# A change to a kernel

A Trainium2 kernel in Tile. Each change is traced through the code before it is run; then its result is given, and at the end why.

## The inputs

From the reference program:

~~~python
D_MODEL = 1024
BATCH = 1
SEQ = 512
DEPTH = 1
EPS = 1e-6
POOL_WINDOWS = (2, 4, 8, 16)
POOL_GROUPS = 4
POOL_WIDTH = D_MODEL // 2
POOL_GROUP_DIM = POOL_WIDTH // POOL_GROUPS
DN_HEADS = 8
DN_HEAD_DIM = 128
DN_WIDTH = DN_HEADS * DN_HEAD_DIM
CONV_WIDTH = 4
CHUNK = 64
PEER_HEADS = 8
N_KEYS = 128
N_EXPERTS = N_KEYS * N_KEYS
PEER_TOPK = 16
PEER_HALF = 128
PEER_QUERY_DIM = 2 * PEER_HALF
PEER_BLOCK = 64
SPLIT_POINTS = (
    POOL_WIDTH,
    POOL_WIDTH + 3 * DN_WIDTH,
    POOL_WIDTH + 4 * DN_WIDTH,
    POOL_WIDTH + 4 * DN_WIDTH + DN_HEADS,
    POOL_WIDTH + 4 * DN_WIDTH + 2 * DN_HEADS,
    POOL_WIDTH + 4 * DN_WIDTH + 2 * DN_HEADS + D_MODEL,
)
IN_COLS = POOL_WIDTH + 4 * DN_WIDTH + 2 * DN_HEADS + 2 * D_MODEL
SSD_HEADS = 16
SSD_HEAD_DIM = 64
SSD_INNER = SSD_HEADS * SSD_HEAD_DIM
SSD_GROUPS = 2
SSD_STATE = 128
SSD_CONV = 4
SSD_SCAN_CHUNK = CHUNK
CONV_DIM = SSD_INNER + 2 * SSD_GROUPS * SSD_STATE
SB_HEADS = 16
SB_HEAD_DIM = 64
SB_BLOCK = 128
def setup_inputs(seed=0):
    out = dict(first_inputs(seed))
    for name, value in second_inputs(seed + 1).items():
        if name != "x":
            out[name + "_2"] = value
    return out
def setup_inputs(seed=0):
    import zlib
    import numpy as np
    out = dict(_drawn_inputs(seed))
    spreads = {}
    factors = {'b_gate_2': 8.0, 'conv_b_2': 3.309}
    for name, (base, spread) in spreads.items():
        noise = np.random.default_rng([zlib.crc32(name.encode()), seed]).standard_normal(out[name].shape)
        drawn = base * np.exp(spread * noise) if base else spread * noise
        out[name] = __import__('jax').numpy.asarray(drawn.astype(out[name].dtype))
    for name, factor in factors.items():
        out[name] = (out[name] * factor).astype(out[name].dtype)
    return out
~~~

## The kernel

This version passes the check below. Parts that the changes do not touch are left out, as marked.

~~~python
# ... lines 1 to 3 stand in the diff
import concourse.tile as tile
from concourse import mybir
F32 = mybir.dt.float32
F32R = mybir.dt.float32r
BF = mybir.dt.bfloat16
I32 = mybir.dt.int32
U32 = mybir.dt.uint32
AF = mybir.ActivationFunctionType
OP = mybir.AluOpType
AX = mybir.AxisListType
PSUM = bass.MemoryType.PSUM
DRAM = bass.MemoryType.DRAM
EPS = 1e-6
S, D = 512, 1024
NT = 4
H1 = 8
TOPK = 16
WINS = (2, 4, 8, 16)
PAIRS = [(a, min(16, 16 // (a + 1))) for a in range(16)]
NCAND = sum(n for _, n in PAIRS)
V_MIX, V_PS, V_CW, V_DNN, V_FFN, V_NPRE = 0, 8, 12, 108, 109, 117
V_CW2, V_CB2, V_BG2, V_SSDN, V_N = 125, 173, 185, 201, 209
R_AL, R_DTB, R_AL2, R_DTB2, R_DSK, R_INV, R_IOTA, R_N = 0, 8, 16, 32, 48, 64, 128, 256
B_FFN, B_FIN, B_POST = 0, 1024, 2048
class K:
    def __init__(self, tc, ctx, a, plan=None):
        self.tc, self.nc, self.ctx, self.a = tc, tc.nc, ctx, a
        self.n = 0
        self.plan, self.rec = plan, []
        self.fetched, self.parts, self.cur = {}, {}, 0
        self.t, self.bg, self.nest = 0.0, [], False
# ... lines 35 to 41 stand in the diff
    def dump(self, name, ap):
        if name in self.a:
            self.nc.sync.dma_start(out=self.a[name], in_=ap)
    def spawn(self, gen, delay=0.0, slack=1.5):
        task = [gen, self.t + delay, slack]
        self.bg.append(task)
        return task
    def step(self, task):
        try:
            d = next(task[0])
        except StopIteration:
            self.bg.remove(task)
            return False
        task[1] = max(task[1], self.t - task[2]) + d
        return True
    def pump(self):
        if self.nest:
            return
        self.nest = True
        for task in list(self.bg):
            while task[1] <= self.t and self.step(task):
                pass
        self.nest = False
    def drain(self, task):
        nested, self.nest = self.nest, True
        while task in self.bg:
            if task[1] > self.t and not nested:
                self.t = task[1]
                for o in list(self.bg):
                    if o is not task:
                        while o[1] <= self.t and self.step(o):
                            pass
            if task in self.bg:
                self.step(task)
        self.nest = nested
    def until(self, cond):
        while not cond():
            self.t = max(self.t, min(o[1] for o in self.bg))
            self.pump()
    def mm(self, ps, l, r, **kw):
        n = 1
        for d in r.shape[1:]:
            n *= d
        self.nc.tensor.matmul(ps, l, r, **kw)
        self.t += max(n, 64) * (4 if r.dtype == F32 else 1) / 2400
    def tr(self, ps, src, ident):
        self.nc.tensor.transpose(ps, src, ident)
        self.t += 0.11
    def rsqrt(self, pool, out, v, tag):
        nc = self.nc
        shp = list(v.shape)
        t = pool.tile(shp, F32, name=self.nm("rt"), tag=tag, bufs=2)
        nc.vector.tensor_scalar(out.bitcast(I32), v.bitcast(I32), 1, None, op0=OP.logical_shift_right)
        nc.vector.tensor_scalar(out.bitcast(I32), out.bitcast(I32), -1, 0x5F3759DF, op0=OP.mult, op1=OP.add)
        for _ in range(3):
            nc.vector.tensor_tensor(t, out, out, OP.mult)
            nc.vector.scalar_tensor_tensor(out=t, in0=t, scalar=-0.5, in1=v, op0=OP.mult, op1=OP.mult)
            nc.vector.scalar_tensor_tensor(out=out, in0=t, scalar=1.5, in1=out, op0=OP.add, op1=OP.mult)
    def split(self, src, hi, lo, scale=None):
        nc = self.nc
        if scale is None:
            nc.scalar.copy(hi, src)
            nc.vector.tensor_tensor(lo, src, hi.bitcast(F32), OP.subtract)
        else:
# ... lines 106 to 121 stand in the diff
        self.fetched[i] = raw
    def part(self, i):
        if i in self.parts or i >= len(self.plan):
# ... lines 125 to 141 stand in the diff
        self.cur += 1
        self.rec.append((name, idx))
        if self.plan is None:
            self.plan_ = self.rec
            self.plan = self.rec
            self.part(i)
            self.plan = None
        else:
# ... lines 150 to 160 stand in the diff
            c = src.shape[1]
            return h.rearrange("p (c w) -> p c w", c=c), l.rearrange("p (c w) -> p c w", c=c)
        return h, l
    def mm3(self, ps, terms, mid=None):
        n = 3 * len(terms)
        i = 0
        for (lh, ll, rh, rl) in terms:
            for l, r in ((lh, rh), (lh, rl), (ll, rh)):
                self.mm(ps, l, r, start=(i == 0), stop=(i == n - 1))
                i += 1
            if i % 6 == 0:
                self.pump()
            if mid and i == n // 2:
                mid()
    def proj_feat(self, name, idxs, act, consume, bufs=2, mid=None):
        ah, al = act
        j = 0
        for i in idxs:
            h, l = self.slab(name, i)
            kc, w = h.shape[1], h.shape[2]
            for jj in range(w // 128):
                ps = self.pmm.tile([128, 512], F32, name=self.nm("pf"), tag="mm", bufs=bufs)
                sl = slice(jj * 128, jj * 128 + 128)
                self.mm3(ps, [(h[:, c, sl], l[:, c, sl], ah[:, c, :], al[:, c, :]) for c in range(kc)], mid)
                if jj == w // 128 - 1:
                    self.ahead()
                consume(j, ps)
                j += 1
    def proj_tok(self, name, i, act, consume, tag=("mm", 2)):
        ah, al = act
        pst = [self.pmm.tile([128, 2, 256], F32, name=self.nm("pt"), tag=tag[0], bufs=tag[1])
               for _ in range(2)]
        for hf in range(2):
            h, l = self.slab(name, i, hf)
            for t in range(NT):
                sl = slice(t * 128, t * 128 + 128)
                for c in range(4):
                    lh, ll = ah[:, 4 * hf + c, sl], al[:, 4 * hf + c, sl]
                    for k, (x, y) in enumerate(((lh, h), (lh, l), (ll, h))):
                        self.mm(pst[t // 2][:, t % 2, :], x, y[:, c, :],
                                start=(hf == 0 and c == 0 and k == 0 and t % 2 == 0),
                                stop=(hf == 1 and c == 3 and k == 2 and t % 2 == 1),
                                skip_group_check=True)
                self.pump()
                if t == NT - 1:
                    self.ahead()
                if hf == 1 and t % 2 == 1:
                    consume(t - 1, pst[t // 2])
    def norm_feat(self, src, rs, wcol, dh, dl, tag="tp"):
        nc = self.nc
        for t in range(NT):
            nc.vector.tensor_scalar(src[:, t, :], src[:, t, :], rs[:, t:t + 1], None, op0=OP.mult)
        self.feat(src, dh, dl, lambda c: self.vec[:, wcol + c:wcol + c + 1])
    def feat(self, src, dh, dl, scale, pool=None):
        nc = self.nc
        for c in range(8):
            ps = (pool or self.pmm).tile([128, 512], F32, name=self.nm("tp"), tag="tp", bufs=2)
            for t in range(NT):
                self.tr(ps[:, t * 128:(t + 1) * 128], src[:, t, c * 128:(c + 1) * 128], self.ident)
            self.split(ps, dh[:, c, :], dl[:, c, :], scale(c))
    def sumsq_rs(self, src, rs, div, junk):
        nc = self.nc
        ss = self.sm.tile([128, NT], F32, name=self.nm("ss"), tag="ss4", bufs=2)
        for t in range(NT):
            nc.scalar.activation(junk, src[:, t, :], AF.Square, accum_out=ss[:, t:t + 1])
        v = self.sm.tile([128, NT], F32, name=self.nm("vv"), tag="vv4", bufs=2)
        nc.vector.tensor_scalar(v, ss, 1.0 / div, EPS, op0=OP.mult, op1=OP.add)
        self.rsqrt(self.sm, rs, v, "rt4")
    def softplus(self, pool, out, x, tag):
        nc = self.nc
        shp = list(x.shape)
        def T():
            return pool.tile(shp, F32, name=self.nm("sp"), tag=tag + str(T.k), bufs=1)
        T.k = 0
        ab = T(); T.k = 1
        e = T(); T.k = 2
        s = T(); T.k = 3
        s2 = T(); T.k = 4
        q = T()
        nc.scalar.activation(ab, x, AF.Abs)
        nc.scalar.activation(e, ab, AF.Exp, scale=-1.0)
        nc.vector.tensor_scalar(s, e, 2.0, None, op0=OP.add)
        nc.vector.reciprocal(s, s)
        nc.vector.tensor_tensor(s, s, e, OP.mult)
        nc.vector.tensor_tensor(s2, s, s, OP.mult)
        nc.vector.tensor_scalar(q, s2, 2.0 / 15, 2.0 / 13, op0=OP.mult, op1=OP.add)
        for k in (11, 9, 7, 5, 3, 1):
            nc.vector.tensor_tensor(q, q, s2, OP.mult)
            nc.vector.tensor_scalar(q, q, 2.0 / k, None, op0=OP.add)
        nc.vector.tensor_tensor(q, q, s, OP.mult)
        nc.vector.scalar_tensor_tensor(out=out, in0=x, scalar=0.0, in1=q, op0=OP.max, op1=OP.add)
    def consts(self):
        nc, a = self.nc, self.a
        self.ctx.enter_context(self.tc.manual_schedule())
        cp = self.ctx.enter_context(self.tc.tile_pool(name="consts", bufs=1))
        self.cp = cp
        self.ident = cp.tile([128, 128], F32, name="ident")
        self.triu = cp.tile([128, 128], F32, name="triu")
        self.vec = cp.tile([128, V_N], F32, name="vec")
        self.row = cp.tile([128, R_IOTA], F32, name="row")
        nc.sync.dma_start(out=self.ident, in_=a["c_ident"])
        nc.sync.dma_start(out=self.vec, in_=a["vec"])
# ... lines 263 to 269 stand in the diff
        nc.vector.memset(self.ones, 1.0)
        self.identb = cp.tile([128, 128], BF, name="identb")
        nc.vector.tensor_copy(self.identb, self.ident)
        self.mnegb = cp.tile([128, 128], BF, name="mnegb")
        nc.vector.tensor_copy(self.mnegb, masks[:, 0:128])
        self.triur = cp.tile([128, 128], F32R, name="triur")
        nc.vector.tensor_copy(self.triur, self.triu)
        self.msb = cp.tile([128, 128], BF, name="msb")
        nc.vector.tensor_copy(self.msb, masks[:, 128:256])
        self.hbg = cp.tile([128, 16], F32, name="hbg")
        nc.vector.tensor_scalar(self.hbg, self.vec[:, V_BG2:V_BG2 + 16], 0.5, None, op0=OP.mult)
        self.big = self.ctx.enter_context(self.tc.tile_pool(name="big", bufs=1))
    def block1(self):
        with self.tc.tile_pool(name="block1sm", bufs=1) as self.sm:
            self.block1_()
    def block1_(self):
        nc, a, tc = self.nc, self.a, self.tc
        vec = self.vec
        with ExitStack() as ctx:
            big = self.big
            self.pmm = ctx.enter_context(tc.tile_pool(name="b1ps", bufs=1, space=PSUM))
            self.wk = ctx.enter_context(tc.tile_pool(name="b1wk", bufs=1))
            self.dr = ctx.enter_context(tc.tile_pool(name="b1dr", bufs=1, space=DRAM))
            big_tile = lambda n, dt, tag: big.tile([128, 8, 512], dt, name=n, tag=tag)
            xnh, xnl = big_tile("xnh", F32R, "A"), big_tile("xnl", F32R, "B")
            x_t = big.tile([128, NT, D], F32, name="x_t", tag="C")
            for t in range(NT):
                nc.sync.dma_start(out=x_t[:, t, :], in_=a["x"][t * 128:(t + 1) * 128, :])
            junk = big.tile([128, D], F32, name="junk0", tag="D")
            rs = self.sm.tile([128, NT], F32, name="rs1")
            self.sumsq_rs(x_t, rs, D, junk)
            self.norm_feat(x_t, rs, V_MIX, xnh, xnl)
            xn = (xnh, xnl)
            w3 = self.wk.tile([128, 528], F32, name="w3", tag="sg", bufs=4)
            w3r = self.wk.tile([128, 2, 264], F32R, name="w3r", tag="sg", bufs=4)
            ws = w3[:, :128].rearrange("p (c w) -> p c w", c=8)
            nc.sync.dma_start(out=ws, in_=a["w_ba"])
            wsh, wsl = (w3r[:, i, :128].rearrange("p (c w) -> p c w", c=8) for i in range(2))
            self.split(ws, wsh, wsl)
            pba = self.pmm.tile([128, NT, 16], F32, name="pba", tag="tp", bufs=2)
            for t in range(NT):
                sl = slice(t * 128, t * 128 + 128)
                self.mm3(pba[:, t, :], [(xnh[:, c, sl], xnl[:, c, sl], wsh[:, c, :], wsl[:, c, :])
                                        for c in range(8)])
            sm = self.sm
            sh = [128, NT, H1]
            self.dn = {"rq": sm.tile(sh, F32, name="rq")}
            ba = self.spawn(self.decay_rates(pba), 1.0)
            merged = big_tile("merged", F32, "C")
            G0 = self.delta_tiles(0)
            self.delta_qk(0, G0, xn)
            self.drain(ba)
            zs = big_tile("zs", F32, "E")
            bg0 = self.spawn(self.delta_bg(0, G0, zs), 1.0)
            self.delta_v(0, G0, xn)
            def put_z(j, ps):
                nc.scalar.activation(zs[:, j, :], ps, AF.Silu)
                self.zdone = j + 1
            self.zdone = 0
            self.proj_feat("w_in_t", range(28, 36), xn, put_z)
            NG = 4
            sgs = []
            def gate_b(i):
                sg = self.wk.tile([128, 528], F32, name=self.nm("sgb"), tag="sg", bufs=NG)[:, :512]
                def put_g(j, ps):
                    nc.scalar.activation(sg, ps, AF.Tanh, scale=0.5)
                self.proj_feat("w_in_t", [44 + i], xn, put_g)
                sgs.append(sg)
            self.pool_in(xn)
            self.drain(bg0)
            G1 = self.delta_tiles(1)
            self.delta_qk(1, G1, xn)
            bg1 = self.spawn(self.delta_bg(1, G1, zs), 1.0)
            self.delta_v(1, G1, xn)
            self.pool_up(xn, merged)
            for i in range(NG):
                gate_b(i)
            self.drain(bg1)
            ofh, ofl = big_tile("ofh", F32R, "F"), big_tile("ofl", F32R, "G")
            for h in range(H1):
# ... lines 350 to 352 left out
            h_out = big.tile([128, NT, D], F32, name="h_out", tag="E")
            for t in range(NT):
                nc.sync.dma_start(out=h_out[:, t, :], in_=a["x"][t * 128:(t + 1) * 128, :])
            mh, ml = big_tile("mh", F32R, "H"), big_tile("ml", F32R, "D")
# ... lines 357 to 412 left out
    def conv(self, f, ps, base, nf, out_ap, bias=None):
# ... lines 414 to 421 left out
        kw = {} if bias is None else dict(bias=bias)
        nc.scalar.activation(out_ap, y if len(out_ap.shape) == 2 else y.rearrange("p (n t) -> p n t", n=NT),
                             AF.Silu, **kw)
    def pool_in(self, xn):
        nc, a, vec = self.nc, self.a, self.vec
        wk = self.wk
        pw = wk.tile([128, 4, 128], F32, name="pw", tag="pw")
        nc.sync.dma_start(out=pw, in_=a["pool_w_t"])
        yhl = self.big.tile([128, 2, 4, 512], F32R, name="yhl", tag="D")
        yh, yl = self.yhl = yhl[:, 0], yhl[:, 1]
        def put_x():
            def f(gi, ps):
# ... lines 434 to 441 left out
                while d < win:
# ... lines 443 to 453 left out
                def late():
                    yield 4.7
                    py = self.pmm.tile([128, 512], F32, name=self.nm("py"), tag="tp", bufs=2)
                    self.mm(py, pw[:, gi, :], p, start=True, stop=True)
                    self.split(py, yh[:, gi, :], yl[:, gi, :], vec[:, V_PS + gi:V_PS + gi + 1])
# ... lines 459 to 462 left out
        nc, wk = self.nc, self.wk
# ... lines 464 to 493 left out
        nc, wk, sm, dn = self.nc, self.wk, self.sm, self.dn
# ... lines 495 to 536 left out
        nc, wk = self.nc, self.wk
# ... lines 538 to 552 left out
    def delta_bg(self, gi, g, zs):
        nc, wk, sm, dn = self.nc, self.wk, self.sm, self.dn
# ... lines 555 to 560 left out
        for hh in range(HG):
# ... lines 562 to 565 left out
            DTs.append(DT)
# ... lines 567 to 660 left out
        while g["v"] < HG:
# ... lines 662 to 675 left out
                R = wk.tile([128, 512], F32, name=self.nm("R"), tag="R", bufs=1).rearrange("p (h d) -> p h d", h=HG)
                for hh in range(HG):
                    nc.vector.scalar_tensor_tensor(out=R[:, hh, :], in0=pk[:, hh, :],
                                                   scalar=dn["neg"][:, n, h0 + hh:h0 + hh + 1], in1=vs[:, n, hh, :],
                                                   op0=OP.mult, op1=OP.add)
                nc.vector.tensor_tensor(vs[:, n], pq, b4(dn["eg"]), OP.mult)
                yield 2.0
            pt = bank("ptr")
            for hh in range(HG):
                self.mm(pt[:, hh, :], U[:, hh, n, :], R[:, hh, :], start=True, stop=True)
            if n < NT - 1:
                yield 0.5
            w = wk.tile([128, 512], F32, name=self.nm("w"), tag="w", bufs=1).rearrange("p (h d) -> p h d", h=HG)
            nc.vector.tensor_tensor(w, pt, cc[:, n, :, None].to_broadcast([128, HG, 128]), OP.mult)
            if n < NT - 1:
                wd = wk.tile([128, 512], F32, name=self.nm("wd"), tag="wd", bufs=1).rearrange("p (h d) -> p h d", h=HG)
                nc.vector.tensor_tensor(wd, w, b4(dn["edl"]), OP.mult)
                yield 1.8
                pS = bank("pS")
                for hh in range(HG):
                    self.mm(pS[:, hh, :], kt[:, n, hh, :], wd[:, hh, :], start=True, stop=True)
                if n:
                    for hh in range(HG):
                        nc.vector.scalar_tensor_tensor(out=St[:, hh, :], in0=St[:, hh, :],
                                                       scalar=dn["egl"][:, n, h0 + hh:h0 + hh + 1], in1=pS[:, hh, :],
                                                       op0=OP.mult, op1=OP.add)
                else:
                    nc.vector.tensor_copy(St, pS)
            else:
                yield 1.5
            po = bank("po")
            for hh in range(HG):
                self.mm(po[:, hh, :], AT[:, hh, n, :], w[:, hh, :], start=True, stop=True)
            od = vs[:, n]
            if n:
                nc.vector.tensor_tensor(od, od, po, OP.add)
            else:
                nc.vector.tensor_copy(od, po)
            jk = wk.tile([128, HG, 128], F32, name=self.nm("jk"), tag="cy", bufs=5)
            nc.vector.tensor_tensor(jk, od, od, OP.mult)
            nc.vector.tensor_reduce(out=so[:, n, :], in_=jk, axis=AX.X, op=OP.add)
            yield 1.8
        rq = dn["rq"][:, :, h0:h0 + HG]
        s2 = sm.tile(sh, F32, name=self.nm("s2o"), tag="s2o", bufs=2)
        nc.vector.scalar_tensor_tensor(out=s2, in0=rq, scalar=1.0 / 128, in1=rq, op0=OP.mult, op1=OP.mult)
        nc.vector.tensor_tensor(so, so, s2, OP.mult)
        nc.vector.tensor_scalar(so, so, 1.0 / 128, EPS, op0=OP.mult, op1=OP.add)
        ro = sm.tile(sh, F32, name=self.nm("ro"), tag="ro", bufs=2)
        self.rsqrt(sm, ro, so, "rto")
        nc.vector.scalar_tensor_tensor(out=ro, in0=rq, scalar=128.0 ** -0.5, in1=ro, op0=OP.mult, op1=OP.mult)
        for hh in range(HG):
            nc.vector.tensor_tensor(vs[:, :, hh, :], vs[:, :, hh, :],
                                    ro[:, :, hh:hh + 1].to_broadcast([128, NT, 128]), OP.mult)
        while self.zdone < h0 + HG:
            yield 2.0
        yield 3.0
        for hh in range(HG):
            ps = self.pmm.tile([128, 512], F32, name=self.nm("tpo"), tag="sc", bufs=4)
            for t in range(NT):
                self.tr(ps[:, t * 128:(t + 1) * 128], vs[:, t, hh, :], self.ident)
            nc.vector.scalar_tensor_tensor(out=zs[:, h0 + hh, :], in0=ps, scalar=self.vec[:, V_DNN:V_DNN + 1],
                                           in1=zs[:, h0 + hh, :], op0=OP.mult, op1=OP.mult)
        yield 0.1
    def peer(self):
        with self.tc.tile_pool(name="peersm", bufs=1) as self.sm:
            self.peer_()
    def peer_(self):
        nc, a, tc, sm, big = self.nc, self.a, self.tc, self.sm, self.big
        h = self.h
        NE = 128
        ND = S - 128
        with ExitStack() as ctx:
            wk = self.wk = ctx.enter_context(tc.tile_pool(name="pwk", bufs=1))
            dr = ctx.enter_context(tc.tile_pool(name="pdr", bufs=1, space=DRAM))
            Gd = dr.tile([ND // 32, 128, 128, 32], F32, name="Gd")
            Ad = dr.tile([NE // 4, 128, 4, ND], F32, name="Ad")
            pmain = ctx.enter_context(tc.tile_pool(name="pps", bufs=1, space=PSUM))
            self.pmm = pmain
            ctx2 = ExitStack()
            self.ptp = ctx2.enter_context(tc.tile_pool(name="pps1", bufs=1, space=PSUM))
# ... lines 756 to 762 stand in the diff
            self.sumsq_rs(h, rs, D, hn[:, 3, :])
            for t in range(NT):
                nc.vector.tensor_scalar(hn[:, t, :], h[:, t, :], rs[:, t:t + 1], None, op0=OP.mult)
            hnh = big.tile([128, 8, 512], F32R, name="hnh", tag="F")
            hnl = big.tile([128, 8, 512], F32R, name="hnl", tag="G")
            self.feat(hn, hnh, hnl, lambda c: self.vec[:, V_FFN + c:V_FFN + c + 1], self.ptp)
            nc.vector.tensor_tensor(hn[:, 0, :], hn[:, 0, :], wf, OP.mult)
            kt = big.tile([128, 2, H1, 128], F32, name="kt", tag="C")
            keys = [kt[:, i] for i in range(2)]
            nc.sync.dma_start(out=keys[0], in_=a["keys1"])
            nc.sync.dma_start(out=keys[1], in_=a["keys2"])
            vi = hn[:, 1:3, :].rearrange("p a (t r f h k) -> p (a t) r f h k", t=2, r=2, f=2, h=H1)
            tile = lambda n, k: wk.tile([128, 512], F32, name=self.nm(n), tag=f"oh{k}", bufs=2)
            self.rv = vi[:, :, 0]
            self.rix = vi[:, :, 1].bitcast(U32)
            def select(hh, q):
                yield 1.5
                sc = []
                for hf in range(2):
                    ps = self.ptp.tile([128, NT, 128], F32, name=self.nm("psc"), tag="tp", bufs=2)
                    for t in range(NT):
                        self.mm(ps[:, t, :], q[hf][:, t * 128:(t + 1) * 128], keys[hf][:, hh, :],
                                start=True, stop=True)
                    sc.append(tile("sc", 2 + hf).rearrange("p (t k) -> p t k", t=NT))
                    nc.scalar.copy(sc[hf], ps)
                yield 2.0
                for t in range(NT):
                    for hf in range(2):
                        self.top16(sc[hf][:, t, :], wk.tile([128, 128], F32, name=self.nm("sc2"), tag="sc2", bufs=2),
                                   self.rv[:, t, hf, hh, :], self.rix[:, t, hf, hh, :])
                        yield 1.0
            def put_q(j, ps):
                q.append(tile("q", j % 2))
                nc.scalar.copy(q[j], ps)
                if j % 2:
                    self.sel = self.spawn(select(j // 2, q[j - 1:]))
            q = []
            self.proj_feat("w_q_t", range(16), (hnh, hnl), put_q)
            def chain():
                while self.sel in self.bg:
                    yield 1.0
                yield from self.route(0)
                gather.append(self.spawn(self.gather(hn), slack=30.0))
                for t in (1, 2, 3):
                    yield from self.route(t)
                    yield from self.gates(t, Gd)
            gather = []
            routing = self.spawn(chain())
            def down(i):
                wh, wl = self.slab("down_t", i)
                ps = pmain.tile([128, 512], F32, name=self.nm("pa"), tag="mm", bufs=2)
                self.mm3(ps[:, :ND], [(wh[:, c, :], wl[:, c, :], hnh[:, c, 128:], hnl[:, c, 128:])
                                      for c in range(8)])
# ... lines 816 to 832 stand in the diff
                nc.sync.dma_start(out=dst, in_=Gd[:, :, 4 * ib:4 * ib + 4, :].rearrange("b j i t -> j b i t"))
            def load_s(ib):
                if 4 * ib < n0:
                    nc.sync.dma_start(out=ar[:, ib % 2], in_=Ad[ib])
                    load_g(gr[:, ib % 2], ib)
            def weigh(act, g):
                w = wk.tile([128, 512], F32, name=self.nm("wr"), tag="oh1", bufs=2)[:, :ND]
                wh = wk.tile([128, 512], F32R, name=self.nm("wrh"), tag="oh0", bufs=2)[:, :ND]
                wl = wk.tile([128, 512], F32R, name=self.nm("wrl"), tag="oh2", bufs=2)[:, :ND]
                b3 = lambda t_: t_.rearrange("p (b t) -> p b t", t=32)
                nc.vector.tensor_tensor(b3(w), b3(act), g, OP.mult)
                nc.scalar.copy(wh, w)
                nc.vector.tensor_tensor(wl, w, wh.bitcast(F32), OP.subtract)
                return wh, wl
            self.nup = 0
            def up(i, whl):
                uh, ul = self.slab("up_t", i)
                wh, wl = whl
                for t in range(3):
                    sl = slice(t * 128, t * 128 + 128)
                    for k, (l, r) in enumerate(((wh, uh), (wh, ul), (wl, uh))):
                        for f in range(2):
# ... lines 855 to 866 stand in the diff
                    gf[ib] = wk.tile([128, ND // 32, 4, 32], F32, name=self.nm("gf"), tag="st", bufs=2)
                    load_g(gf[ib], ib)
            load_f(n0 // 4)
            si, fresh = 0, []
            def staged():
                nonlocal si
                i = si
                si += 1
                r = weigh(ar[:, (i // 4) % 2, i % 4, :], gr[:, (i // 4) % 2, :, i % 4, :])
                if i % 4 == 3:
                    load_s(i // 4 + 2)
                return i, r
            pend = [staged()]
            done = 0
            for i in range(n0, NE):
                if i % 4 == 0:
                    load_f(i // 4 + 1)
                ps = down(i)
                at = wk.tile([128, ND], F32, name=self.nm("at"), tag="eq", bufs=2)
                nc.scalar.activation(at, ps, AF.Gelu)
                pend.append((i, weigh(at, gf[i // 4][:, :, i % 4, :])))
                up(*pend.pop(0))
                while si < n0 and si * (NE - n0) < (i - n0 + 1) * n0:
                    pend.append(staged())
                    up(*pend.pop(0))
            while si < n0:
                pend.append(staged())
                up(*pend.pop(0))
            for p in pend:
                up(*p)
            self.drain(gather[0])
            self.l_dve = lambda i: False
            for t in range(3):
                nc.vector.tensor_tensor(h[:, t + 1, :].rearrange("p (f d) -> p f d", f=2),
                                        h[:, t + 1, :].rearrange("p (f d) -> p f d", f=2), ys[t], OP.add)
            self.dump("d_hy", h)
    def top16(self, src, tmp, vo, io):
        nc = self.nc
        nc.vector.max(out=vo[:, 0:8], in_=src)
        nc.vector.max_index(out=io[:, 0:8], in_max=vo[:, 0:8], in_values=src)
        nc.vector.match_replace(out=tmp, in_to_replace=vo[:, 0:8], in_values=src, imm_value=-3e38)
        nc.vector.max(out=vo[:, 8:16], in_=tmp)
        nc.vector.max_index(out=io[:, 8:16], in_max=vo[:, 8:16], in_values=tmp)
    def route(self, t):
        nc, wk = self.nc, self.wk
        W = lambda n, shp, dt=F32, b=1: wk.tile(shp, dt, name=self.nm(n), tag=n, bufs=b)
        v, ix = self.rv[:, t], self.rix[:, t]
        xf = W("rxf", [128, 2, H1, 16])
        nc.vector.tensor_copy(xf, ix)
        nc.vector.tensor_scalar(xf[:, 0], xf[:, 0], 128.0, None, op0=OP.mult)
        cand = W("cand", [128, H1, NCAND])
        cidx = W("cidx", [128, H1, NCAND])
        for eng, src, dst in ((nc.vector, v, cand), (nc.gpsimd, xf, cidx)):
            o = 0
            for a_ in range(5):
                nb = PAIRS[a_][1]
                eng.tensor_tensor(dst[:, :, o:o + nb], src[:, 1, :, 0:nb],
                                  src[:, 0, :, a_:a_ + 1].to_broadcast([128, H1, nb]), OP.add)
                o += nb
            d = dst[:, :, o:o + 6].rearrange("p h (a b) -> p h a b", a=3)
            eng.tensor_tensor(d[:, :, :, 0], src[:, 0, :, 5:8], src[:, 1, :, 0:1].to_broadcast([128, H1, 3]), OP.add)
            eng.tensor_tensor(d[:, :, :, 1], src[:, 0, :, 5:8], src[:, 1, :, 1:2].to_broadcast([128, H1, 3]), OP.add)
            o += 6
            eng.tensor_tensor(dst[:, :, o:o + 8], src[:, 0, :, 8:16], src[:, 1, :, 0:1].to_broadcast([128, H1, 8]),
                              OP.add)
        yield 2.0
        tv = W("tv", [128, H1, 16])
        pos = W("pos", [128, H1, 16], U32)
        ct = W("ct", [128, 2, NCAND])
        for h in range(H1):
            self.top16(cand[:, h, :], ct[:, h % 2, :], tv[:, h, :], pos[:, h, :])
            yield 1.0
        gate = W(f"gate{t == 0}", [128, H1, 16])
        s8 = [128, H1, 16]
        nc.vector.tensor_tensor(gate, tv, tv[:, :, 0:1].to_broadcast(s8), OP.subtract)
        pf = W("pf", [128, H1, 16])
        nc.vector.tensor_copy(pf, pos)
        ef = W("ef", [128, H1, 16])
        for h in range(H1):
            for k in range(16):
# ... lines 947 to 964 left out
        nc, wk = self.nc, self.wk
# ... lines 966 to 1021 left out
    def gather(self, hn):
        nc, a, wk = self.nc, self.a, self.wk
        eid, gate = self.eid0
        h = self.h
        ru = self.big.tile([128, 4, D], F32, name="ringu", tag="A")
        rv = self.big.tile([128, 4, D], F32, name="ringv", tag="B")
# ... lines 1028 to 1030 left out
        for hh in range(H1 + 1):
            for k in range(16):
                if hh < H1:
                    items.append((0, 16 * hh + k))
                if hh:
                    items.append((1, 16 * (hh - 1) + k))
        AH = 5
        pos = [0, 0]
        def fetch(n):
            if n < len(items):
                kind, s = items[n]
                nc.gpsimd.indirect_dma_start(
                    out=(ru, rv)[kind][:, s % 4, :], out_offset=None, in_=a[("down", "up")[kind]],
                    in_offset=bass.IndirectOffsetOnAxis(ap=eid[:, s:s + 1], axis=0))
        for n in range(3):
            fetch(n)
        yield 5.0
        for n, (kind, s) in enumerate(items):
            fetch(n + 3)
            if kind == 0:
                nc.vector.scalar_tensor_tensor(out=hn[:, 3, :], in0=ru[:, s % 4, :], scalar=1.0, in1=hn[:, 0, :],
# ... lines 1052 to 1060 left out
    def decay(self, pd, gh, gl, col, nb, out):
# ... lines 1062 to 1064 left out
        for n in range(NT):
            for i, g in enumerate((gh, gl)):
                self.mm(pd[:, n, :], g[:, n, col:col + 1].to_broadcast([128, 128]), self.triur,
                                 start=False, stop=bool(i), skip_group_check=True)
        for n in range(NT):
            nc.scalar.activation(out[:, n, :], pd[:, n, :], AF.Exp, bias=nb[:, n, col:col + 1])
    def block2(self):
        with self.tc.tile_pool(name="block2sm", bufs=1) as self.sm:
            self.block2_()
    def block2_(self):
# ... lines 1075 to 1077 left out
        TK = lambda n, tag, dt=F32: big.tile([128, NT, D], dt, name=n, tag=tag)
        with ExitStack() as ctx:
            wk = self.wk = ctx.enter_context(tc.tile_pool(name="swk", bufs=1))
            self.pmm = ctx.enter_context(tc.tile_pool(name="sps", bufs=1, space=PSUM))
# ... lines 1082 to 1085 left out
            xt, zt, yt, vt, og = TK("xt", "D"), TK("zt", "A"), TK("yt", "B"), TK("v2t", "H"), B8("og", "C")
# ... lines 1087 to 1098 left out
            def put_xs(f, ps):
                nonlocal late
# ... lines 1101 to 1118 left out
            yfh, yfl = B8("yfh", "D", F32R), B8("yfl", "A", F32R)
# ... lines 1120 to 1127 left out
        with ExitStack() as ctx:
            wk = self.wk = ctx.enter_context(tc.tile_pool(name="bwk", bufs=1))
            self.pmm = ctx.enter_context(tc.tile_pool(name="bps", bufs=1, space=PSUM))
            oh, ol = B8("oh2", "D", F32R), B8("ol2", "A", F32R)
# ... lines 1132 to 1149 left out
            def filler(f, which, mid):
                if f < 8:
                    qk_slab(f, which, mid)
                else:
                    i = len(sgs)
                    sgs.append(self.gate2(xn, 44 + i, 8 + i, mid, AF.Identity))
# ... lines 1156 to 1176 left out
            while len(sgs) < NG:
                sgs.append(self.gate2(xn, 44 + len(sgs), 8 + len(sgs)))
            for i in range(8):
                if i >= NG:
                    sgs.append(self.gate2(xn, 44 + i, 8 + i))
# ... lines 1182 to 1187 left out
        with ExitStack() as ctx:
            wk = self.wk = ctx.enter_context(tc.tile_pool(name="cwk", bufs=1))
            self.pmm = ctx.enter_context(tc.tile_pool(name="cps", bufs=1, space=PSUM))
            out = TK("out2", "F")
            wpost = wk.tile([128, D], F32, name="wpost", tag="wpost")
            nc.sync.dma_start(out=wpost, in_=a["brow"][:, B_POST:B_POST + D].to_broadcast([128, D]))
# ... lines 1194 to 1196 left out
            def put_o(i):
                def f(t, ps):
# ... lines 1199 to 1207 left out
                    nc.vector.tensor_scalar(s1, s1, 1.0 / D, EPS, op0=OP.mult, op1=OP.add)
# ... lines 1209 to 1217 left out
    def norms2(self, xnh, xnl, xs):
        nc, a, sm, wk, h = self.nc, self.a, self.sm, self.wk, self.h
        wf = wk.tile([128, D], F32, name="wfin", tag="cbs")
        nc.sync.dma_start(out=wf, in_=a["brow"][:, B_FIN:B_FIN + D].to_broadcast([128, D]))
# ... lines 1222 to 1229 left out
        nc.vector.tensor_scalar(v, ss[:, 0], 1.0 / D, EPS, op0=OP.mult, op1=OP.add)
# ... lines 1231 to 1233 left out
        nc.vector.tensor_scalar(v, v, 1.0 / D, EPS, op0=OP.mult, op1=OP.add)
# ... lines 1235 to 1244 left out
        nc, a, sm, wk = self.nc, self.a, self.sm, self.wk
# ... lines 1246 to 1283 left out
    def scan(self, xt, yt):
        nc, wk, r, bc, bt = self.nc, self.wk, self.sr, self.bc, self.bt
# ... lines 1286 to 1295 left out
        def across(n):
            for g in range(2):
# ... lines 1298 to 1306 left out
                if n:
                    py = self.pmm.tile([128, 8, 64], F32, name=self.nm("pyo"), tag="sc", bufs=2)
                    self.mm(py, bc[:, 2 + g, n * 128:n * 128 + 128], St[:, g], start=True, stop=True)
                    tmp = wk.tile([128, 8, 64], F32, name=self.nm("yo"), tag="cy", bufs=5)
                    nc.vector.tensor_tensor(tmp, py, b8(r["ecs"]), OP.mult)
# ... lines 1312 to 1333 left out
        def apply(h, DT):
            py = self.pmm.tile([128, NT, 64], F32, name=self.nm("pyd"), tag="sd", bufs=2)
            for n in range(NT):
                self.mm(py[:, n, :], DT[:, n, :], xt[:, n, h * 64:h * 64 + 64], start=True, stop=True)
            yh = yt[:, :, h * 64:h * 64 + 64]
            nc.vector.tensor_tensor(yh, yh, py, OP.add)
# ... lines 1340 to 1356 left out
    def scan_norm(self, task, yt, zt):
        nc, sm = self.nc, self.sm
        while task in self.bg:
# ... lines 1360 to 1380 left out
    def stick(self, s_, vt, og, oh, ol):
        nc, wk = self.nc, self.wk
# ... lines 1383 to 1385 left out
        for f in range(8):
# ... lines 1387 to 1403 left out
            for p in parts:
# ... lines 1405 to 1407 left out
                if p is parts[0]:
                    yield
            yield
            for t_ in (hi, lo):
                for kb in range(NT):
                    c, n = seg[kb]
                    for kk in range(kb, NT):
                        cc, nn = seg[kk]
                        off = (kk - kb) * 128
                        self.mm(ps[:, c + off:c + n], self.trilr if kk == kb else self.nonesr, t_[:, cc:cc + nn],
                                start=False, stop=(kk == NT - 1 and t_ is lo), skip_group_check=True)
# ... lines 1419 to 1443 left out
def layout(inp):
# ... lines 1445 to 1447 left out
    o["x"] = g["x"].reshape(S, D)
# ... lines 1449 to 1496 left out
def emit(nc, a, run, plan=None, wrap=None):
    with tile.TileContext(nc) as tc:
        with ExitStack() as ctx:
            k = K(tc, ctx, a, plan)
# ... lines 1501 to 1504 left out
def new_core():
    import concourse.bacc as bacc
# ... lines 1507 to 1514 left out
def program(arrays, outs, run, wrap=None):
    nc = new_core()
    plan = emit(nc, tensors(nc, arrays, outs), run)
    nc = new_core()
    emit(nc, tensors(nc, arrays, outs), run, plan, wrap)
    return nc
def kernel(**inputs):
    from concourse.bass_utils import run_bass_kernel_spmd
    arrays = layout(inputs)
    nc = program(arrays, {"out": (S, D)}, K.main)
    r = run_bass_kernel_spmd(nc, [arrays], core_ids=[0])
    return r.results[0]["out"].reshape(1, S, D)
~~~

## The check

Each version is built for the chip and then run in the instruction-level simulator with its race detector on. The run must end, and the outputs must be finite and agree with the reference within bounds. A version can fail by a data race, a semaphore race, a deadlock, NaN or inf, wrong values, a read of memory that it has not written, or a refusal by the build. The simulator fills memory that was never written with NaN and refuses most reads of bytes that still belong to an earlier tile. Tile gives a tile its slot at its first write; tiles of one tag take their slots in the order in which the code first writes them, while other ready work may be reordered; a deadlock over slots is found when the kernel is built.

## Change 1, to the kernel above

~~~diff
--- before.py
+++ after.py
@@ -1,3 +1,4 @@
+from collections import deque
 from contextlib import ExitStack
 import numpy as np
 import concourse.bass as bass
@@ -35,7 +36,6 @@
         self.pace, self.pace2, self.gpace = 5.0, 3.3, 3.2
         self.rpace = 3.4
         self.l_dve = lambda i: False
-        self.xraw = None
     def nm(self, s):
         self.n += 1
         return f"{s}_{self.n}"
@@ -106,16 +106,12 @@
             nc.scalar.activation(hi, src, AF.Copy if isinstance(scale, float) else AF.Identity, scale=scale)
             nc.vector.scalar_tensor_tensor(out=lo, in0=src, scalar=scale, in1=hi.bitcast(F32),
                                            op0=OP.mult, op1=OP.subtract)
-    RAW, HL = 2, 2
     def fetch(self, i):
-        if i in self.fetched or i >= len(self.plan):
+        if i in self.fetched or i >= len(self.plan) or not self.raws:
             return
         name, idx = self.plan[i]
         src = self.a[name][idx]
-        if self.xraw and i % 2:
-            raw = self.xraw.tile([128, 1024], F32, name=self.nm("raw"), tag="rawx", bufs=1)
-        else:
-            raw = self.wp.tile([128, 1024], F32, name=self.nm("raw"), tag="raw", bufs=self.RAW)
+        raw = self.raws.popleft()
         if len(src.shape) == 3:
             src = src.rearrange("p c w -> p (c w)")
         self.nc.sync.dma_start(out=raw, in_=src)
@@ -125,17 +121,19 @@
             return
         self.fetch(i)
         raw = self.fetched[i]
-        h = self.wp.tile([128, 1024], F32R, name=self.nm("wh"), tag="wh", bufs=self.HL)
-        l = self.wp.tile([128, 1024], F32R, name=self.nm("wl"), tag="wl", bufs=self.HL)
+        h = self.wp.tile([128, 1024], F32R, name=self.nm("wh"), tag="wh", bufs=2)
+        l = self.wp.tile([128, 1024], F32R, name=self.nm("wl"), tag="wl", bufs=2)
         self.nc.scalar.copy(h, raw)
         eng = self.nc.vector if self.l_dve(i) else self.nc.gpsimd
         eng.tensor_tensor(l, raw, h.bitcast(F32), OP.subtract)
         self.parts[i] = (h, l)
         self.fetched[i] = None
+        if len(self.raws) < self.nraw:
+            self.raws.append(raw)
     def ahead(self):
         if self.plan is not None:
             self.part(self.cur + 1)
-            for k in range(self.cur + 2, self.cur + 1 + self.RAW + bool(self.xraw)):
+            for k in range(self.cur + 2, self.cur + 8):
                 self.fetch(k)
     def slab(self, name, *idx):
         i = self.cur
@@ -150,11 +148,9 @@
             assert self.plan[i] == (name, idx)
             self.part(i)
             if i == 0:
-                for k in range(1, self.RAW):
-                    self.fetch(k)
+                self.fetch(1)
                 self.part(1)
-                for k in range(1, self.RAW):
-                    self.fetch(1 + k)
+                self.fetch(2)
         h, l = self.parts.pop(i)
         src = self.a[name][idx]
         if len(src.shape) == 3:
@@ -263,7 +259,9 @@
         nc.scalar.dma_start(out=self.row, in_=a["row"][:, 0:R_IOTA].to_broadcast([128, R_IOTA]))
         nc.scalar.dma_start(out=self.triu, in_=a["c_triu"])
         self.wp = self.ctx.enter_context(self.tc.tile_pool(name="weights", bufs=1))
-        masks = self.wp.tile([128, 1024], F32, name="masks", tag="raw", bufs=self.RAW)
+        self.nraw = 2
+        self.raws = deque(self.wp.tile([128, 1024], F32, name=f"raw{i}") for i in range(2))
+        masks = self.raws[1]
         nc.scalar.dma_start(out=masks[:, 0:128], in_=a["c_mneg"])
         nc.scalar.dma_start(out=masks[:, 128:256], in_=a["c_msb"])
         self.ones = cp.tile([128, 128], F32, name="ones")
@@ -756,7 +754,9 @@
             hn = big.tile([128, NT, D], F32, name="hn", tag="D")
             wf = big.tile([128, D], F32, name="wf", tag="A")
             nc.sync.dma_start(out=wf, in_=a["brow"][:, B_FFN:B_FFN + D].to_broadcast([128, D]))
-            self.xraw = wk
+            xraw = [wk.tile([128, D], F32, name="rawx")]
+            self.raws.extend(xraw)
+            self.nraw = 3
             self.iota = sm.tile([128, 128], F32, name="iota")
             nc.sync.dma_start(out=self.iota, in_=a["row"][:, R_IOTA:].to_broadcast([128, 128]))
             rs = sm.tile([128, NT], F32, name="rsf")
@@ -816,17 +816,19 @@
                 self.ahead()
                 return ps[:, :ND]
             n0 = 0
-            while routing in self.bg:
+            def stage():
+                nonlocal n0
                 st = wk.tile([128, 4, ND], F32, name=self.nm("st"), tag="st", bufs=2)
                 for k in range(4):
                     nc.scalar.activation(st[:, k, :], down(n0 + k), AF.Gelu)
                 nc.sync.dma_start(out=Ad[n0 // 4], in_=st)
                 n0 += 4
+            while routing in self.bg:
+                stage()
             self.pace = self.pace2
             self.l_dve = lambda i: i % 4 == 0
-            ctx2.close()
-            py = ctx.enter_context(tc.tile_pool(name="pps2", bufs=1, space=PSUM))
-            ys = [py.tile([128, 2, 512], F32, name=f"y{t}") for t in range(1, NT)]
+            self.raws.extend(hn[:, 1 + i, :] for i in range(2))
+            self.nraw = 5
             ar = big.tile([128, 2, 4, ND], F32, name="ar", tag="C")
             gr = big.tile([128, 2, ND // 32, 4, 32], F32, name="gr", tag="H")
             def load_g(dst, ib):
@@ -855,12 +857,17 @@
                             self.mm(ys[t][:, f, :], l[:, sl], r[:, f * 512:(f + 1) * 512],
                                     start=(self.nup == 0 and k == 0), stop=(self.nup == NE - 1 and k == 2))
                     self.pump()
-                if self.nup == NE - 4:
-                    self.xraw = None
+                if self.nup == NE - 8:
+                    self.nraw = 2
                 self.ahead()
                 self.nup += 1
             load_s(0)
             load_s(1)
+            if n0 < NE:
+                stage()
+            ctx2.close()
+            py = ctx.enter_context(tc.tile_pool(name="pps2", bufs=1, space=PSUM))
+            ys = [py.tile([128, 2, 512], F32, name=f"y{t}") for t in range(1, NT)]
             gf = {}
             def load_f(ib):
                 if n0 <= 4 * ib < NE:
~~~

### Trace

1. Hunks, in order.
   - `deque` is imported and `self.xraw = None` goes.
   - `fetch` pops a tile from `self.raws`, and returns when there is none, instead of allocating tag "raw" or "rawx".
   - `part` fixes wh/wl at bufs=2 and appends the raw back when `len(self.raws) < self.nraw`.
   - `ahead` fetches `range(self.cur + 2, self.cur + 8)`.
   - `slab` start-up uses constants 1 and 2.
   - `consts` creates raw0 and raw1 in pool "weights"; masks is raw1.
   - `peer_` adds "rawx" from wk, and nraw becomes 3.
   - `stage()` is factored out; `hn[:, 1]` and `hn[:, 2]` join the deque, and nraw becomes 5.
   - In `up`, nraw becomes 2 at `NE - 8`.
   - One more `stage()` runs before `ctx2.close()`; the pool pps2 and `ys` move below it.

2. Start-up with a plan. The deque is [r0, r1]. `part(0)` fetches slab 0 into r0, splits it and returns it: [r1, r0]. `self.fetch(1)` takes r1, which held the masks. Those masks were read by two `tensor_copy` instructions emitted earlier, and Tile orders the new DMA write after reads of the same tile. `part(1)` returns r1: [r0, r1]. `self.fetch(2)` takes r0: [r1]. The first `ahead` has cur=1: `part(2)` returns r0 and gives [r1, r0], then fetches 3 and 4 empty the deque. No KeyError arises at `raw = self.fetched[i]`, because fetches go in index order.

3. Can `fetch` skip a slab that `part` then needs? Steady state with two raws: after `ahead` at cur, slabs cur+2 and cur+3 are fetched and the deque is empty. The next `ahead` parts the older one, returns its raw and fetches one more. The chain holds. `self.fetched[i] = None` keeps the key, so no slab is fetched twice.

4. Entry of peer. rawx joins and the deque is [rawx]. The next `ahead` returns one (length 1 < 3) and fetches two slabs, so three are in flight. Each raw is a full [128, 1024] F32 tile, and `[128, D]` has the same shape. The new tile replaces an old 4 KiB "rawx" tag, so no space question opens.

5. Does giving `hn[:, 1 + i, :]` away lose live data? `vi = hn[:, 1:3, :]` carries rv and rix, which `route` reads. The extension stands after `while routing in self.bg`, so every route has been emitted. The gather uses `hn[:, 0, :]` and `hn[:, 3, :]`. Rows 1 and 2 are free there, and Tile tracks the overlap with the earlier reads.

6. The moved `stage()`. `nonlocal n0` binds the local of `peer_`. `down` writes pmain tag "mm", and the activation writes "st", as before. `load_s(0)` and `load_s(1)` run first and test `4 * ib < n0` with the older n0. If n0 were 4 there, `ar[:, 1]` would be skipped and later read. Routing spans four route passes and three gates, while each stage covers only four downs, so a large n0 is likely; its value depends on left-out lines. `ys` is bound before the first call of `up`. The ptp users were emitted earlier, so closing later is harmless.

7. The five-raw phase. After the extension the deque holds the two hn rows. The next `ahead` parts one slab, appends its raw, and fetches three more. From then on slabs cur+2 to cur+6 are in flight and the deque is empty; the range allows cur+7, so there is always an unfetched slab for a returned raw. Both `down` and `up` call `ahead` after every slab.

8. Does `self.nraw = 2` retire three raws? At nup = 120, before `ahead`, the deque is empty. `part(cur+1)` tests `len(self.raws) < self.nraw`: 0 < 2, so the raw is appended. The fetch loop pops it at once for cur+6. The next slab repeats this: 0 < 2, append, pop. At nup = 127 the same holds. The test counts free raws, not raws in circulation, so nothing is dropped. Five raws go on rotating, rawx and two hn rows among them.

9. Does something else remove them? `self.raws` is a new name, so the printed diff has all its uses: none after `NE - 8` touches it. `fetch` stops only for `i >= len(self.plan)`, and the plan spans the whole kernel. Hence block2's slabs (for instance the gate slabs of `gate2`) are fetched into rawx and hn until the plan runs out.

10. What owns those bytes by then? rawx came from wk, the pool "pwk", entered in `ctx` of `peer_` and closed when that function ends. hn has tag "D" of `big`, which has bufs=1. block2 asks for `TK("xt", "D")`, later `yfh` on "D" and `oh2` on "D". Each needs hn's slot at its first write.

11. How do those meet? A tile's release depends on all its accessors. hn's accessors now include weight DMAs and splits emitted deep in block2, after the xt writes, as the raw returns every five slabs. Order is the code's under `manual_schedule()`. The first write of xt needs slot D, whose release waits for hn accesses that stand later in the program. Those wait in turn: the wh slot for a later `part` frees only after matmuls of earlier slabs, whose PSUM results `put_xs` and the later consumers drain in code order behind xt. Waits thus run both ways. rawx has the same shape of problem against the pool "swk", if that pool takes the bytes of "pwk".

12. The recording build, with `plan` None, comes first in `program`. `ahead` does nothing there, so the deque holds all free raws and rotates. At nraw=2, three returns are dropped (lengths 4, 3 and 2 before each return), and the last two stay. Whether these are raw0 and raw1 depends on the slab count modulo 5, which rests on n0. Unless the count is lucky, this build already keeps rawx or an hn row and meets the same cycle; the planned build meets it in any case.

13. Weighing. Start-up, mask reuse, the hn row choice and the moved stage close on printed lines, apart from the small n0 question. The retirement does not work: the deque is empty when tested, so borrowed tiles outlive their owners. The forecast is a slot deadlock found at build, the first write of tag D in block2 waiting for an hn release that stands behind it. Less likely labels for the same fault are a refusal of a tile from a closed pool, or an access to bytes of another tile.

Verdict before the run: it deadlocks (chance of passing: 7 in 100).

### Result

The version deadlocked.

~~~text
DeadlockException: Deadlock detected!
  line 1531, in kernel: nc = program(arrays, {"out": (S, D)}, K.main)
  line 1524, in program: plan = emit(nc, tensors(nc, arrays, outs), run)
  line 1505, in emit: with tile.TileContext(nc) as tc:
~~~

## Trying a fix

Steps 8, 11 and 12 found it; line 1524 quotes `plan = emit(...)`, the recording build of step 12, and 1505 the exit of `TileContext`, where deadlocks show. No tile is named. Retirement must go by identity: only `raw0` and `raw1` may return after `NE - 8`.

~~~diff
--- before.py
+++ after.py
@@ -129,5 +129,5 @@
         self.parts[i] = (h, l)
         self.fetched[i] = None
-        if len(self.raws) < self.nraw:
+        if self.nraw > 2 or any(raw is r for r in self.rawown):
             self.raws.append(raw)
     def ahead(self):
@@ -262,4 +262,5 @@
         self.nraw = 2
         self.raws = deque(self.wp.tile([128, 1024], F32, name=f"raw{i}") for i in range(2))
+        self.rawown = list(self.raws)
         masks = self.raws[1]
         nc.scalar.dma_start(out=masks[:, 0:128], in_=a["c_mneg"])
@@ -860,4 +861,5 @@
                 if self.nup == NE - 8:
                     self.nraw = 2
+                    self.raws = deque(b for b in self.raws if any(b is r for r in self.rawown))
                 self.ahead()
                 self.nup += 1
~~~

The recording build filters its five free raws down to two at `nup` 120. The planned build has at most five slabs in flight then; the last is split by `nup` 124, still inside `peer_`. Two permanent raws keep the fetch chain whole, so no KeyError should arise. What remains is a fault hidden behind the deadlock, such as a small `n0` or an ordering upset by the moved `stage()`; nothing printed points to one. Chance of passing: 86 in 100.

The patched version passed the check.

The run confirms that letting only `raw0` and `raw1` return after `NE - 8` ends the deadlock; nothing was run on a chip. The patch cures the fault for the check, and borrowing with five raws before that point is kept. The small-`n0` doubt and the moved `stage()` raised no fault in this run. The need for the filter beside the identity test is not proven.

## Why change 1 failed

The rule, from Tile: a tile is released only after all its accessors, and a later tile that needs its slot waits for that release at its first write. Before the change each `fetch` allocated a tile of its own, and "rawx" came from `wk` only while `self.xraw` was set. `self.xraw = None` at `NE - 4` stopped that inside `peer_`, and no row of `hn` was lent.

On a chip. The build stops while the instructions are being ordered, so no program exists and nothing reaches a chip.

The trace in hindsight. The forecast was right. Steps 8 to 11 found that the count does not retire the borrowed tiles and why tag "D" then closes a cycle. Step 11's "Order is the code's under `manual_schedule()`" is right for each engine; the cycle needs only the slot and data waits that the step then names. Step 12 found the build that actually stopped, and its lengths 4, 3 and 2 follow from the code. Step 13 is false for that build in "the deque is empty when tested": the test saw 4 first. Empty deques belong to the planned build, which was not run for the failing version. Step 12 left the surviving pair open on the slab count modulo 5 alone; the order of the three earlier raws, set by a slab count modulo 3 from the rawx extension to the hn extension, matters too. That the patched version passes, with retirement alone changed, bears out that the surviving pair was not raw0 and raw1. Which borrowed tile survived, rawx or a row of `hn`, rests on left-out lines and is not reported, so tag "D" is one possible place of the cycle in the build that stopped, not the proven one. Step 6 leaned on a guess that `n0` is large; the patched version keeps those lines, so that doubt did not bite, nor did the hn row choice of step 5.

To carry over. When a rotating buffer list borrows tiles from a shorter-lived pool or tag, check that exactly those tiles leave the list, by identity or by some other sure means, before their owner's slot is needed again. Where retirement goes by a count, trace the test with the list's real length in each build, with prefetch and without.
